# A change to a kernel

A Trainium2 kernel in raw Bass. Each change is traced through the code before it is run; then its result is given, and at the end why.

## The inputs

From the reference program:

~~~python
D_MODEL = 1024
BATCH = 1
SEQ = 512
DEPTH = 2
HEAD_DIM = 64
N_TOK_HEADS = 12
TOK_W = N_TOK_HEADS * HEAD_DIM
N_MEM_HEADS = 4
MEM_W = N_MEM_HEADS * HEAD_DIM
MIX_W = TOK_W + MEM_W
N_MEM = 256
Q_BLOCK = 128
DECAY_LORA = 64
AAA_LORA = 64
GATE_LORA = 128
RWKV_SHIFT_W = 3 * TOK_W + DECAY_LORA + AAA_LORA + GATE_LORA
RWKV_IN_W = RWKV_SHIFT_W + MEM_W
FOX_IN_W = 4 * TOK_W + N_TOK_HEADS + MEM_W
N_EXPERTS = 64
TOP_K = 6
D_EXPERT = 256
D_SHARED = 256
ROUTED_SCALE = 2.5
EXPERT_BLOCK = 128
N_FOX_LAYERS = (DEPTH + 1) // 2
N_RWKV_LAYERS = DEPTH // 2
DEEPNORM_ALPHA = (2 * DEPTH) ** 0.25
DEEPNORM_BETA = (8 * DEPTH) ** -0.25
LN_EPS = 1e-5
GN_EPS = 64e-5
kernel_name = 'hybrid_fox_rwkv7_memxattn_moe_deepnorm'
~~~

## The kernel

This version passes the check below. Parts that the changes do not touch are left out, as marked.

~~~python
from contextlib import ExitStack
import numpy as np
import concourse.bass as bass
from concourse import mybir
F32, BF16, F16, I32, U32 = mybir.dt.float32, mybir.dt.bfloat16, mybir.dt.float16, mybir.dt.int32, mybir.dt.uint32
ALU, ACT, AX = mybir.AluOpType, mybir.ActivationFunctionType, mybir.AxisListType
P = 128
D = 1024
T = 512
NT = T // P
KD = D // P
DEPTH = 2
HD = 64
NH = 12
NMH = 4
TOKW = NH * HD
MEMW = NMH * HD
NMEM = 256
E = 64
# ... lines 20 to 31 left out
BY_VECTOR = 2
BY_TENSOR = TOPK - BY_VECTOR
FIXED = 4
ROUNDS = 5
HALF = (PAIRS - 2) // ROUNDS // 2
ROUTED_SCALE = 2.5
ALPHA = (2 * DEPTH) ** 0.25
LN_EPS = 1e-5
# ... lines 40 to 45 stand in the diff
    def __init__(self, eng, sem, start=0):
        self.eng, self.sem, self.n = eng, sem, start
    def inc(self, ins):
        ins.then_inc(self.sem, 1)
        self.n = self.n + 1
        return ins
    def __call__(self, ins):
        self.inc(ins)
        self.eng.wait_ge(self.sem, self.n)
# ... lines 55 to 58 left out
    def sem(self, name):
        self.sems.append(self.nc.alloc_semaphore(name=name))
        return self.sems[-1]
# ... lines 62 to 69 left out
def constants(K, scope):
    nc = K.nc
    def sb(name, shape, dt=F32):
        return scope.enter_context(nc.sbuf_tensor(name, shape, dt))
    K.ident = sb("ident", [P, P])
    K.before = sb("before", [P, P], BF16)
    K.ident16 = sb("ident16", [P, P], BF16)
    K.causal = sb("causal", [P, P], BF16)
    K.upto = sb("upto_f32", [P, P])
    K.ones = sb("ones_f32", [P, P])
    K.heads = sb("heads", [P, P])
    K.masks4 = sb("masks4", [P, 4 * P], BF16)
    K.level = sb("level", [P, 7, P], BF16)
    K.blocks = sb("blocks", [P, P // BW, BW], BF16)
    K.ones16 = sb("ones16", [P, P], BF16)
    K.iota_e = sb("iota_e", [P, E])
    K.iota_s = sb("iota_s", [P, LEVELS, 2, SLOTS], F16)
    K.even = sb("even", [P, MAX_PASSES // 2])
    K.iota_j = sb("iota_j", [P, TOPK])
    K.levels = sb("levels", [P, EXTRA])
    K.rev_e = sb("rev_e", [P, E])
    K.rev_col = sb("rev_col", [P, 1])
    K.rank_at = sb("rank_at", [P, E])
    K.is_sorted = sb("is_sorted", [P, 1])
    K.fixed_rank = sb("fixed_rank", [P, 1])
    K.e_col16 = sb("e_col16", [P, 1], BF16)
    K.slot_cols = sb("slot_cols", [P, NT, PAIRS, 4], BF16)
    K.rank = sb("rank", [P, NT, E])
    K.gates = sb("gates", [P, NT, TOPK])
    K.plan_pair = sb("plan_pair", [1, MAX_PASSES + 4], I32)
    K.plan_level = sb("plan_level", [1, MAX_PASSES + 4], I32)
    K.plan_slot = sb("plan_slot", [1, MAX_PASSES + 4], I32)
    K.plan_turn = sb("plan_turn", [1, MAX_PASSES + 4], I32)
    K.plan_end = sb("plan_end", [1, PAIRS], I32)
    K.plan_turns = sb("plan_turns", [1, 1], I32)
    K.plan_expert = sb("plan_expert", [1, E], I32)
    scratch = sb("iota_scratch", [P, T // 2], I32)
    K.constants_made = scope.enter_context(nc.semaphore("constants_made"))
    ranked = K.rank_at[:, 4:E].rearrange("p (i j k) -> p i j k", i=ROUNDS, k=2)
    def make(pool):
        step = Chain(pool, K.constants_made)
        step.inc(pool.memset(K.ident[:], 0.0))
        step.inc(pool.memset(K.before[:], 1.0))
        step.inc(pool.memset(K.ones16[:], 1.0))
        step.inc(pool.memset(K.ident16[:], 0.0))
        step.inc(pool.memset(K.causal[:], 0.0))
        step.inc(pool.memset(K.upto[:], 1.0))
        step.inc(pool.memset(K.ones[:], 1.0))
        step.inc(pool.memset(K.rank[:], -1.0))
        step(pool.memset(K.slot_cols[:], 0.0))
        step.inc(pool.affine_select(out=K.ident[:], in_=K.ident[:], compare_op=ALU.not_equal, fill=1.0, base=0,
                                    pattern=[[-1, P]], channel_multiplier=1))
        K.ident_made = step.n
        step.inc(pool.affine_select(out=K.ident16[:], in_=K.ident16[:], compare_op=ALU.not_equal, fill=1.0, base=0,
                                    pattern=[[-1, P]], channel_multiplier=1))
        step.inc(pool.affine_select(out=K.causal[:], in_=K.causal[:], compare_op=ALU.is_ge, fill=-1e30, base=0,
                                    pattern=[[-1, P]], channel_multiplier=1))
        step.inc(pool.affine_select(out=K.upto[:], in_=K.upto[:], compare_op=ALU.is_ge, fill=0.0, base=0,
                                    pattern=[[1, P]], channel_multiplier=-1))
        step.inc(pool.affine_select(out=K.before[:], in_=K.before[:], compare_op=ALU.is_ge, fill=0.0, base=-1,
                                    pattern=[[1, P]], channel_multiplier=-1))
        for dst, pattern, base, mult in (
# ... lines 132 to 139 left out
            n = int(np.prod(dst.shape[1:]))
            made = scratch[:, 0:n]
            step(pool.iota(made, pattern=pattern, base=base, channel_multiplier=mult))
            if len(dst.shape) == 3:
                made = made.rearrange("p (l s) -> p l s", l=dst.shape[1])
            elif len(dst.shape) == 4:
                made = made.rearrange("p (i j k) -> p i j k", i=dst.shape[1], k=dst.shape[3])
            step(pool.tensor_copy(dst, made))
# ... lines 148 to 162 left out
        for lv in range(6, -1, -1):
            below = K.level[:, lv - 1, :] if lv else K.ident[:]
            step(pool.tensor_tensor(K.level[:, lv, :], K.level[:, lv, :], below, ALU.subtract))
# ... lines 166 to 171 left out
        K.all_made = step.n
    return make
class FirstPass:
    def __init__(self, K, L, scope):
        def sb(name, shape, dt):
            return scope.enter_context(K.nc.sbuf_tensor(f"first_{name}{L}", shape, dt, side="right"))
        def sem(name):
            return scope.enter_context(K.nc.semaphore(f"first_{name}{L}"))
        self.K = K
# ... lines 181 to 187 left out
        K = self.K
# ... lines 189 to 208 left out
        K = self.K
# ... lines 210 to 216 left out
class SharedExpert:
    def __init__(self, K, L):
# ... lines 219 to 221 left out
        self.src = K.in_["w_sh_down"][L].rearrange("(j p) d -> p j d", p=P)
# ... lines 223 to 228 left out
        self.loaded = scope.enter_context(K.nc.semaphore(f"w_shd{L}_loaded"))
# ... lines 230 to 233 left out
    def load_down(self, eng, room):
        self.w = room.rearrange("p (j d) -> p j d", j=2)
        eng.dma_start(self.w, self.src).then_inc(self.loaded, 16)
def routed_experts_tables(K, L, shared):
    nc, X, XT, ident = K.nc, K.X, K.XT, K.ident
    B = K.banks
    with Phase(nc) as scope:
        def sb(name, shape, dt=F32):
            return scope.enter_context(nc.sbuf_tensor(f"{name}{L}", shape, dt))
        def sem(name):
            return scope.sem(f"route{L}_{name}")
# ... lines 245 to 282 left out
        with nc.Block() as block:
# ... lines 284 to 344 left out
            def _(act):
                act.activation(negexp[:], B[2][:, 0:NT * E].rearrange("p (t e) -> p t e", t=NT), ACT.Exp, scale=-1.0).then_inc(negexp_done, 1)
                for j in range(2):
                    act.wait_ge(sh_gu, j + 1)
                    act.activation(sh_e[:, j, :], B[j][:], ACT.Sigmoid).then_inc(sh_exp, 1)
            @block.vector
            def _(dve):
# ... lines 352 to 391 left out
                at = B[4][:, 0:NT * E].rearrange("p (t e) -> p t e", t=NT)
# ... lines 393 to 440 left out
def load_expert(K, sp, L, e, slot, a, m, third=None):
    name = ("w_exp_gate", "w_exp_up", "w_exp_down")[m]
    src = K.in_[name].rearrange("l e r c -> (l e) r c")[bass.ds(L * E + e, 1)]
    src = src.rearrange("e (p k) f -> p (e k f)", p=P)
    sp.dma_start(third[m][a] if slot == 2 else K.W[:, slot, a, m, :], src).then_inc((K.w_gate, K.w_up, K.w_dn)[m][slot], 16)
def expert_loop(K, L, shared, out=None, next_weights=None):
    nc, B, ident = K.nc, K.banks, K.ident
    with Phase(nc) as scope:
        def sb(name, shape, dt=F32):
            return scope.enter_context(nc.sbuf_tensor(f"{name}{L}", shape, dt))
        def sem(name):
            return scope.sem(f"experts{L}_{name}")
# ... lines 453 to 535 left out
        def keep_xt(eng, s, n, half):
            eng.wait_ge(x_turned, 2 * n + 1 + half)
            dst = xt_room[:, (2 + s) * D + half * 512:(2 + s) * D + half * 512 + 512]
# ... lines 539 to 571 left out
        def down(pe, n, turn, w):
# ... lines 573 to 576 left out
            for half in range(2):
                for j in range(2):
                    for a in range(2):
                        at = j * D + half * 512
# ... lines 581 to 583 left out
        def keep_y(eng, s, n, half):
            wait_from(eng, stored[s], through(n - 2, s))
            eng.wait_ge(down_done, 2 * n + 1 + half)
            dst = y[s][:, half * 512:half * 512 + 512]
            if half == 0:
                eng.activation(dst, B[5][:], ACT.Copy).then_inc(y_a, 1)
            else:
                eng.tensor_copy(dst, B[6][:]).then_inc(y_d, 1)
# ... lines 592 to 726 left out
class Combination:
    def __init__(self, K, L, scope, shared, out, next_weights, room):
        def sem(name):
            return scope.sem(f"combine{L}_{name}")
        self.K, self.shared, self.out, self.next_weights = K, shared, out, next_weights
# ... lines 732 to 748 left out
        K, ln = self.K, self.ln
# ... lines 750 to 758 left out
    def products(self, pe):
        B, shared = self.K.banks, self.shared
        pe.wait_ge(shared.loaded, 16)
# ... lines 762 to 784 left out
    def sums(self, dve):
        K, X, B = self.K, self.K.X, self.K.banks
        step = Chain(dve, self.added)
# ... lines 788 to 803 left out
    def scale(self, act):
        K = self.K
        for t in range(NT):
            for j in range(BY_TENSOR):
                act.activation(self.diagonal[:, t, j, :], K.ident[:], ACT.Copy,
                               scale=K.gates[:, t, BY_VECTOR + j:BY_VECTOR + j + 1]).then_inc(self.diagonals, 1)
# ... lines 810 to 815 left out
class LayerNorm:
    def __init__(self, K, scope, name, g, b, room=None):
        nc = K.nc
        self.src = (g, b)
# ... lines 820 to 827 left out
        self.loaded = scope.sem(f"{name}_loaded")
# ... lines 829 to 832 left out
    def load(self, eng):
        for dst, src in zip((self.g, self.b), self.src):
            eng.dma_start(dst[:], src.broadcast_to([P, D])).then_inc(self.loaded, 16)
    def normalize(self, dve, x, t):
        step = Chain(dve, self.steps, t * 3)
# ... lines 838 to 842 left out
        if t == 0:
            dve.wait_ge(self.loaded, 32)
        ins = dve.scalar_tensor_tensor(x, x, self.mv[:, 0:1], self.g[:], ALU.subtract, ALU.mult)
# ... lines 846 to 853 left out
class TileTurner:
    def __init__(self, K, scope, name, banks):
        self.K, self.banks = K, banks
# ... lines 857 to 859 left out
    def turn(self, pe, ln, t):
# ... lines 861 to 863 left out
        for half in range(2):
            bank = self.banks[2 * t + half]
            for q in range(4):
                last = pe.transpose(bank[:, q * P:(q + 1) * P], self.K.Xk[:, t, 4 * half + q, :], self.K.ident[:])
            last.then_inc(self.turned, 1)
    def parts(self, t, half):
        dst = self.K.XT[:, 4 * half:4 * half + 4, t * P:(t + 1) * P]
        return dst, self.banks[2 * t + half][:].rearrange("p (q t) -> p q t", q=4)
    def copy(self, act, t):
        for half in range(2 if t < NT - 1 else 1):
            act.wait_ge(self.turned, 2 * t + half + 1)
            act.activation(*self.parts(t, half), ACT.Copy).then_inc(self.by_act, 1)
# ... lines 876 to 882 left out
class Turner:
    def __init__(self, K, scope, name, src, dst, n_tiles, n_blocks=KD, n_banks=4):
        self.n_banks = n_banks
        self.K, self.dst, self.n_tiles, self.n_blocks, self.src = K, dst, n_tiles, n_blocks, src
# ... lines 887 to 889 left out
    def turn(self, pe):
        for k in range(self.n_blocks):
            if k >= 4:
                pe.wait_ge(self.by_dve if k % 2 else self.by_act, (k - 4) // 2 + 1)
            for t in range(self.n_tiles):
                last = pe.transpose(self.K.banks[k % self.n_banks][:, t * P:(t + 1) * P], self.src[:, t, k, :], self.K.ident[:])
            last.then_inc(self.turned, 1)
    def turn_by_tiles(self, pe, tile_loaded):
        for t in range(self.n_tiles):
            pe.wait_ge(tile_loaded[t], 16)
            for k in range(self.n_blocks):
                ins = pe.transpose(self.K.banks[k][:, t * P:(t + 1) * P], self.src[:, t, k, :], self.K.ident[:])
                if t == self.n_tiles - 1:
                    ins.then_inc(self.turned, 1)
    def copy_even(self, act):
        for k in range(0, self.n_blocks, 2):
            act.wait_ge(self.turned, k + 1)
            act.activation(self.dst[:, k, :], self.K.banks[k % self.n_banks][:, 0:self.n_tiles * P], ACT.Copy).then_inc(self.by_act, 1)
    def copy_odd(self, dve):
        for k in range(1, self.n_blocks, 2):
            dve.wait_ge(self.turned, k + 1)
            dve.tensor_copy(self.dst[:, k, :], self.K.banks[k % self.n_banks][:, 0:self.n_tiles * P]).then_inc(self.by_dve, 1)
    def await_block(self, eng, k):
        eng.wait_ge(self.by_dve if k % 2 else self.by_act, k // 2 + 1)
    def await_all(self, eng):
        eng.wait_ge(self.by_act, self.n_blocks // 2)
        eng.wait_ge(self.by_dve, self.n_blocks // 2)
WC = 256
def fox_layer(K, L, j, make_constants):
    nc, B, arena = K.nc, K.banks, K.arena
    at = [0]
    def carve(parts, shape):
        n = int(np.prod(shape))
        view = arena[0:parts, at[0]:at[0] + n]
        at[0] += n
        return view.rearrange("p (a b) -> p a b", a=shape[0])
    qT = carve(P, (NH // 2, T))
    kT = carve(P, (NH // 2, T))
    v = carve(P, (NT, TOKW))
    sgT = carve(P, (TOKW // P, T))
    qmT = carve(P, (NMH // 2, T))
# ... lines 931 to 937 stand in the diff
    MT = room[:, NM * D:NM * D + KD * NMEM].rearrange("p (k t) -> p k t", k=KD)
    w_in = K.in_["fox_w_in"][j].rearrange("(p k) n -> p k n", k=KD)
    mem_room = ExitStack()
    K.k_memT = mem_room.enter_context(nc.sbuf_tensor("k_memT", [P, NMH // 2, NMEM], F32, side="right"))
    c_parts = mem_room.enter_context(nc.sbuf_tensor("c_parts", [P, NH // 2, T], BF16, side="right"))
    K.v_mem = mem_room.enter_context(nc.sbuf_tensor("v_mem", [P, NMEM // P, MEMW], F32, side="right"))
    with Phase(nc) as scope:
        def sb(name, shape, dt=F32):
# ... lines 946 to 952 stand in the diff
        fl = room[0:NH, NM * D:NM * D + T]
        cT = sb("foxcT", [NH, T])
        chunks = [("q", c) for c in range(3)] + [("k", c) for c in range(3)] + [("v", c) for c in range(3)] \
            + [("g", c) for c in range(3)] + [("m", 0)]
        first_col = {"q": 0, "k": TOKW, "v": 2 * TOKW, "g": 3 * TOKW, "m": 4 * TOKW + NH}
        turner = Turner(K, scope, "fox_turn", K.X[:].rearrange("p t (q k) -> p t k q", k=KD), K.XT, NT, n_banks=KD)
        x_loaded = [sem(f"x_loaded{t}") for t in range(NT)]
        loaded = [sem(f"loaded{s}") for s in range(NB)]
        loaded_f, made, kept_a, kept_d = sem("loaded_f"), sem("made"), sem("kept_a"), sem("kept_d")
        f_made, f_steps, f_act, c_kept, c_moved = (sem(n) for n in ("f_made", "f_steps", "f_act", "c_kept", "c_moved"))
        ones_row = sem("ones_row")
        part = [sb(f"fox_part{i}", [NH, T], BF16) for i in range(3)]
        ln = LayerNorm(K, scope, "mem_ln", K.in_["mem_ln_g"].rearrange("(a d) -> a d", a=1),
                       K.in_["mem_ln_b"].rearrange("(a d) -> a d", a=1))
        mem_turner = Turner(K, scope, "mem_turn", M.rearrange("p t (q k) -> p t k q", k=KD), MT, NM)
# ... lines 968 to 973 stand in the diff
                for t in range(NT):
                    sp.dma_start(K.X[:, t, :], K.in_["x"][0, t * P:(t + 1) * P, :]).then_inc(x_loaded[t], 16)
                sp.dma_start(wf[:], w_in[:, :, 4 * TOKW:4 * TOKW + NH]).then_inc(loaded_f, 16)
                sp.dma_start(bf[:], K.in_["fox_b_f"][j].rearrange("(h a) -> h a", a=1)).then_inc(loaded_f, 16)
                for n, (kind, c) in enumerate(chunks):
                    if n == 1:
                        sp.dma_start(M, K.in_["mem"][0].rearrange("(t p) d -> p t d", p=P)).then_inc(loaded_mem, 16)
                        ln.load(sp)
                    if n == NB:
                        sp.dma_start(w_mem, K.in_["w_mem_kv"].rearrange("(p k) n -> p k n", k=KD)).then_inc(loaded_kv, 16)
# ... lines 984 to 990 stand in the diff
                sp.wait_ge(ones_row, 1)
                for i in range(3):
                    for e in range(2):
                        sp.dma_start(c_parts[HD * e + i:HD * e + i + 1].rearrange("p h t -> p (h t)"), part[i][e:NH:2, :]).then_inc(c_moved, 16)
                sp.wait_ge(c_moved, 16 * 6)
            @block.gpsimd
            def _(pool):
# ... lines 998 to 1005 stand in the diff
                for k in range(KD):
                    turner.await_block(pe, k)
                    last = pe.matmul(B[0][0:NH, :], wf[:, k, :], K.XT[:, k, :], start=(k == 0), stop=(k == KD - 1))
                last.then_inc(f_made, 1)
                for n, (kind, c) in enumerate(chunks):
                    if kind in "KV":
                        pe.wait_ge(loaded_kv, 16)
# ... lines 1013 to 1022 stand in the diff
                                                 start=(k == 0), stop=(k == KD - 1))
                        elif kind == "V":
# ... lines 1025 to 1031 stand in the diff
                        else:
                            for t in range(2):
                                for k in range(KD):
                                    tt = 2 * o + t
                                    last = pe.matmul(bank[:, t * WC:(t + 1) * WC], K.XT[:, k, tt * P:(tt + 1) * P], wc[n % NB][:, k, :],
# ... lines 1037 to 1075 stand in the diff
                        act.wait_ge(f_steps, 2)
                        act.activation(cT[:], cT[:], ACT.Exp, scale=-1.0).then_inc(f_act, 1)
# ... lines 1078 to 1093 stand in the diff
                        dve.wait_ge(f_made, 1)
                        step(dve.tensor_scalar(fl, B[0][0:NH, :], bf[:], None, ALU.add))
                        step(dve.scalar_tensor_tensor(cT[:], fl, -1.0, fl, ALU.mult, ALU.max))
                        dve.wait_ge(f_act, 1)
                        step(dve.tensor_scalar_add(cT[:], cT[:], 1.0))
                        dve.wait_ge(f_act, 2)
                        step(dve.scalar_tensor_tensor(fl, fl, 0.0, cT[:], ALU.min, ALU.subtract))
                    if n == 2:
# ... lines 1102 to 1104 left out
                        step(dve.tensor_tensor(cT[:], cT[:], part[0][:], ALU.subtract))
                        step(dve.tensor_copy(part[1][:], cT[:]))
                        step(dve.tensor_tensor(cT[:], cT[:], part[1][:], ALU.subtract))
                        dve.tensor_copy(part[2][:], cT[:]).then_inc(c_kept, 1)
    pairs = [("tok", i) for i in range(NH // 2)] + [("mem", i) for i in range(NMH // 2)]
    with ExitStack() as scope:
        w_out = OutWeights(K, scope, L)
        with Phase(nc) as att_scope:
            att = attention(K, L, att_scope, pairs, dict(qT=qT, kT=kT, v=v, sgT=sgT, qmT=qmT, probT=probT, prob=prob, bias=c_parts), w_out)
# ... lines 1114 to 1133 left out
class BlockSolver:
    def __init__(self, K, sems, name, heads):
        self.K, self.heads, self.name = K, heads, name
        self.rows = (heads.stop - heads.start) * NT * BLOCKS
        self.stored, self.loaded, self.steps, self.solved = (
            sems.sem(f"solver_{x}{name}") for x in ("stored", "loaded", "steps", "solved"))
    def take_room(self, scope, n_room=None):
        def sb(n, size):
            return scope.enter_context(self.K.nc.sbuf_tensor(f"solver_{n}{self.name}", [P, size], F32, side="right"))
# ... lines 1143 to 1151 left out
    def load(self, sp):
        sp.wait_ge(self.stored, 16 * BLOCKS)
        sp.dma_start(self.n, self.K.blocks_in[self.heads].rearrange("h c b r k -> (h c b) r k")).then_inc(self.loaded, 16)
    def store(self, sp):
        sp.wait_ge(self.solved, 1)
        for i, h in enumerate(range(self.heads.start, self.heads.stop)):
            sp.dma_start(self.K.blocks_out[:, :, :, h, :].rearrange("c b r k -> (c b) r k"),
                         self.w[i * NT * BLOCKS:(i + 1) * NT * BLOCKS]).then_inc(self.K.solved_stored, 16)
    def solve(self, eng):
        step = Chain(eng, self.steps)
# ... lines 1162 to 1164 left out
        eng.wait_ge(self.loaded, 16)
        for t in range(BW - 1, 0, -1):
# ... lines 1167 to 1174 left out
            yield
class Bases:
    def __init__(self, K, R, sems):
        self.K, self.R = K, R
        self.loaded = [sems.sem(f"base_loaded{c}") for c in range(NT)]
        self.turned, self.made = sems.sem("base_turned"), sems.sem("base_made")
    def load(self, sp):
        sp.wait_ge(self.K.solved_stored, 16 * NH)
        for c in range(NT):
            sp.dma_start(self.K.XT[:, 0:GROUPS, c * P:(c + 1) * P],
                         self.K.blocks_out[c].rearrange("b r h k -> (b r) (h k)").rearrange("p (g x) -> p g x", g=GROUPS)).then_inc(self.loaded[c], 16)
    def turn(self, dve, c):
        dve.wait_ge(self.loaded[c], 16)
        for g in range(GROUPS):
            last = dve.transpose(self.K.XT[:, GROUPS + g, c * P:(c + 1) * P], self.K.XT[:, g, c * P:(c + 1) * P])
        last.then_inc(self.turned, 1)
    def expand(self, pool, n, c, g):
        wide = [P, GH, BLOCKS, BW]
        dst = self.R.Tm if n else self.R.W[:, (c % 2) * NH:(c % 2 + 1) * NH, :]
        src = self.K.XT[:, n * GROUPS + g, c * P:(c + 1) * P].rearrange("p (h k) -> p h k", h=GH)
        pool.tensor_tensor(dst[:, GH * g:GH * g + GH, :].rearrange("p h (b k) -> p h b k", b=BLOCKS), src.unsqueeze(2).to_broadcast(wide),
                           self.K.blocks[:].unsqueeze(1).to_broadcast(wide), ALU.mult).then_inc(self.made, 1)
def attention(K, L, scope, pairs, d, w_out, solvers=None, bases=None, first_chunk=None):
    nc, B = K.nc, K.banks
    def sb(nm, shape, dt=F32):
        return scope.enter_context(nc.sbuf_tensor(f"att{L}_{nm}", shape, dt))
    def sem(nm):
        return scope.sem(f"att{L}_{nm}")
    units = [(j, t, e) for j in range(len(pairs)) for t in range(NT) for e in range(2)]
    N, NP, PER = len(units), len(pairs), 2 * NT
    BUFS, AHEAD = 4, 3
    blocks = max(NT if kind == "tok" else NMEM // P for kind, i in pairs)
# ... lines 1207 to 1212 left out
    scored, maxed, exped, inverted, normed, turned, kept, weighed, out = (
        sem(n) for n in ("scored", "maxed", "exped", "inverted", "normed", "turned", "kept", "weighed", "out"))
    steps = sem("steps")
    def n_blocks(n):
        j, t, e = units[n]
        return t + 1 if pairs[j][0] == "tok" else NMEM // P
# ... lines 1219 to 1221 left out
    def sync(sp):
# ... lines 1223 to 1228 left out
        else:
            w_out.load(sp)
            sp.dma_start(K.k_kept, K.k_memT[:]).then_inc(K.mem_stored, 16)
            sp.dma_start(K.v_kept, K.v_mem[:]).then_inc(K.mem_stored, 16)
# ... lines 1233 to 1241 left out
    def tensor(pe):
        def scores(n):
            j, t, e = units[n]
            kind, i = pairs[j]
# ... lines 1246 to 1249 left out
            if kind == "tok":
# ... lines 1251 to 1255 left out
                for rows, bank in halves:
                    pe.matmul(bank[:, t * P:(t + 1) * P], K.ident16[:], K.causal[:], start=False, stop=True, skip_group_check=True).then_inc(scored, 1)
            else:
                for rows, bank in halves:
                    pe.matmul(bank[:, 0:w], d["qmT"][rows, i, t * P:(t + 1) * P], K.k_memT[rows, i, :], start=True, stop=True).then_inc(scored, 1)
        def turn(n):
            pe.wait_ge(normed, n + 1)
            if n >= 2:
                pe.wait_ge(kept, n - 1)
# ... lines 1265 to 1267 left out
        def weigh(j, b):
            kind, i = pairs[j]
            if b == 0:
                pe.wait_ge(kept, PER * (j + 1))
# ... lines 1272 to 1293 left out
        if first_chunk is not None:
            pe.wait_ge(kept, N)
            pe.wait_ge(out, NP)
            first_chunk.products(pe)
    def scalar(act):
        for n in range(N + AHEAD):
# ... lines 1300 to 1306 left out
            if solvers is not None and 1 <= n <= N:
# ... lines 1308 to 1310 left out
                act.activation(pr, pr, ACT.Copy, scale=inv[:, m % BUFS:m % BUFS + 1]).then_inc(normed, 1)
            if n >= AHEAD:
# ... lines 1313 to 1318 left out
                act.activation(probT[j % 2][:, e, 0:nb, t * P:(t + 1) * P],
                               B[4 + m % 2][:, 0:nb * P].rearrange("p (b q) -> p b q", b=nb), ACT.Copy).then_inc(kept, 1)
        if first_chunk is not None:
            first_chunk.keep(act)
    def vector(dve):
        step = Chain(dve, steps)
        def leave(j):
            kind, i = pairs[j]
            dve.wait_ge(weighed, j + 1)
            o = B[6 + j % 2][:]
            if kind == "tok":
                dve.tensor_tensor(K.XT[:, i, :], o, d["sgT"][:, i, :], ALU.mult).then_inc(out, 1)
            else:
                dve.tensor_copy(K.XT[:, TOKW // P + i, :], o).then_inc(out, 1)
        pieces = solvers[1].solve(dve) if solvers is not None else iter(())
        for n in range(N + 1):
# ... lines 1335 to 1355 left out
            j, at = divmod(n - AHEAD - 2 - NT, PER)
# ... lines 1357 to 1368 left out
class OutWeights:
    places = ()
    def __init__(self, K, scope, L):
        self.src = K.in_["w_out"][L].rearrange("(k p) n -> p k n", p=P)
        self.tile = scope.enter_context(K.nc.sbuf_tensor(f"w_out{L}", [P, KD, D], F32))
        self.loaded = scope.enter_context(K.nc.semaphore(f"w_out{L}_loaded"))
    def load(self, eng):
        eng.dma_start(self.tile[:], self.src).then_inc(self.loaded, 16)
    def part(self, k, n):
        return self.tile[:, k, n * 512:(n + 1) * 512]
class LateOutWeights:
    ORDER = (6, 7, 0, 1, 2, 3, 4, 5)
    BANKS = (0, 1, 2, 7, 5, 6, 3, 4)
    places = ((0, 1, 0), (0, 1, 1), (0, 1, 2), (1, 0, 1), (1, 0, 2))
    def __init__(self, K, scope, L, first_six, last_two):
        self.K = K
        self.src = K.in_["w_out"][L].rearrange("(k p) n -> p k n", p=P)
        self.first_six, self.last_two = first_six, last_two
        self.loaded = {k: scope.enter_context(K.nc.semaphore(f"w_out{L}_rows{k}_loaded")) for k in (6, 0, 2, 4)}
    def load_two(self, eng, k):
        room, at = (self.last_two, k - 6) if k >= 6 else (self.first_six, k)
        eng.dma_start(room[:, at:at + 2, :], self.src[:, k:k + 2, :]).then_inc(self.loaded[k], 16)
    def part(self, k, n):
        room, at = (self.last_two, k - 6) if k >= 6 else (self.first_six, k)
        return room[:, at, n * 512:(n + 1) * 512]
    def await_two(self, pe, k):
        pe.wait_ge(self.loaded[k], 16)
# ... lines 1396 to 1398 left out
def output_projection(K, L, w_out, shared, tiles_ready=0):
    nc, B, X = K.nc, K.banks, K.X
    with Phase(nc) as scope:
# ... lines 1402 to 1408 left out
        made, added = (scope.sem(f"outp{L}_{n}") for n in ("made", "added"))
        with nc.Block() as block:
            @block.sync
            def _(sp):
# ... lines 1413 to 1417 left out
                if later:
                    sp.wait_ge(made, 2 * (NT - tiles_ready))
# ... lines 1420 to 1425 left out
            def _(pe):
# ... lines 1427 to 1433 left out
                if tiles_ready:
                    for t in range(tiles_ready, NT):
                        for n in range(2):
                            for k in w_out.ORDER:
                                last = w_out.product(pe, t, n, k)
                            last.then_inc(made, 1)
# ... lines 1440 to 1468 left out
            def _(dve):
                for t in range(NT):
                    for n in range(2):
# ... lines 1472 to 1475 left out
                        bank = B[w_out.BANKS[i] if tiles_ready else 4 + i % 4]
# ... lines 1477 to 1486 left out
GROUPS, GH = 3, 4
def rwkv_layer(K, L, j, finish_last):
    nc, B, arena = K.nc, K.banks, K.arena
    at = [0]
    def carve(parts, shape, start=None):
        n = int(np.prod(shape))
        s = at[0] if start is None else start
        if start is None:
            at[0] += n
        return arena[0:parts, s:s + n].rearrange("p (a b) -> p a b", a=shape[0])
# ... lines 1497 to 1500 left out
    R.kT = carve(P, (TILES, T))
    R.V = carve(P, (NT, TOKW))
    rk_at = at[0]
    R.tiles = carve(P, (2 * TILES, T))
    qmT = carve(P, (NMH, T))[:, 0:NMH // 2]
# ... lines 1506 to 1514 left out
    with ExitStack() as outer:
        def sbo(name, shape, dt=F32):
            return outer.enter_context(nc.sbuf_tensor(f"rwkv_{name}", shape, dt))
# ... lines 1518 to 1522 left out
        with Phase(nc) as scope:
            def sb(name, shape, dt=F32):
                return scope.enter_context(nc.sbuf_tensor(f"rwkv_{name}", shape, dt))
# ... lines 1526 to 1528 left out
            K.k_memT = outer.enter_context(nc.sbuf_tensor("k_memT_back", [P, NMH // 2, NMEM], F32, side="right"))
            K.v_mem = outer.enter_context(nc.sbuf_tensor("v_mem_back", [P, NMEM // P, MEMW], F32, side="right"))
# ... lines 1531 to 1533 left out
        pairs = [("mem", i) for i in range(NMH // 2)]
# ... lines 1535 to 1544 left out
class RwkvWeights:
    def __init__(self, K, scope, R, j):
        flat, at = K.room_flat, [0]
        def carve(parts, n):
            at[0] += n
            return flat[0:parts, at[0] - n:at[0]]
        self.I, self.R, self.j = K.in_, R, j
        self.src = K.in_["rwkv_w_in"][j].rearrange("(p k) n -> p k n", k=KD)
# ... lines 1553 to 1555 left out
        self.loaded = [scope.sem(f"rin_loaded{s}") for s in range(WBUFS)]
# ... lines 1557 to 1561 left out
        I, j = self.I, self.j
# ... lines 1563 to 1568 left out
        for src, o in vectors:
# ... lines 1570 to 1572 left out
def rwkv_inputs(K, R, j, weights, qmT, solvers, sems):
    nc, B = K.nc, K.banks
    with ExitStack() as scope:
        def sb(name, shape, dt=F32):
            return scope.enter_context(nc.sbuf_tensor(f"rin_{name}", shape, dt))
        def sem(name):
            return sems.sem(f"rin_{name}")
        wc, loaded, small = weights.tiles, weights.loaded, weights.small
# ... lines 1581 to 1594 left out
        made, copied, mixed, steps, vec_t, vec_k, zeroed, bent, gated = (
            sem(n) for n in ("made", "copied", "mixed", "steps", "vec_t", "vec_k", "zeroed", "bent", "gated"))
# ... lines 1597 to 1615 left out
        with nc.Block() as block:
# ... lines 1617 to 1779 left out
            def _(dve):
                step = Chain(dve, steps)
                def mix(i):
                    dve.wait_ge(copied, i + 1)
                    hi, dst = h[i % 2], dests[i]
# ... lines 1785 to 1845 left out
def rwkv_chunks(K, R, j, bases, solvers, attend, w_out):
    nc, B = K.nc, K.banks
    with Phase(nc) as scope:
        def sb(name, shape, dt=F32):
            return scope.enter_context(nc.sbuf_tensor(f"rck_{name}", shape, dt))
        def sem(name):
            return scope.sem(f"rck_{name}")
        W = [R.W[:, s * NH:(s + 1) * NH, :] for s in range(2)]
        Tm, Xm, QT5, QT6 = R.Tm, R.Xm, R.QT5, R.QT6
        A = sb("A", [P, NH, 3 * P])
        loaded, base_made = sem("loaded"), bases.made
# ... lines 1857 to 1896 left out
        def l_products(pe, n):
# ... lines 1898 to 1901 left out
            for q0 in (0, 2):
                for h0 in range(l_banks[q0][1].start, l_banks[q0][1].stop, 2):
                    for e in range(2):
                        i, p = heads(h0 + e)
                        at = (h0 // 2) % 4
# ... lines 1907 to 1909 left out
        def a_products(pe, n, h0):
# ... lines 1911 to 1918 left out
            for part in range(2):
                for h in (h0, h0 + 1):
                    i, p = heads(h)
                    src, cols, ar = ((R.bT, slice(0, P), slice(P, 2 * P)), (R.kT, slice(P, 3 * P), slice(0, 2 * P)))[part]
# ... lines 1923 to 1945 left out
        def keep_l(dve, n):
            for q, (bank, hs) in enumerate(l_banks):
                dve.wait_ge(l_made, 2 * n + q // 2 + 1)
                nh = len(range(hs.start, hs.stop, 2))
                src = B[bank][:, 0:nh * P].rearrange("p (h t) -> p h t", h=nh)
# ... lines 1951 to 1971 left out
        first_chunk.keep = lambda act: keep_tokens(act, 0)
# ... lines 1973 to 1975 left out
        def carve(shape):
            n = int(np.prod(shape))
            room[0] += n
            return K.room_flat[:, room[0] - n:room[0]].rearrange("p (a b) -> p a b", a=shape[0])
# ... lines 1980 to 1983 left out
        S = [solvers[s].w_room[:, TILES * P:TILES * (P + HD)].rearrange("p (i d) -> p i d", i=TILES) for s in range(2)]
# ... lines 1985 to 1991 left out
        with nc.Block() as block:
# ... lines 1993 to 2267 left out
            def _(dve):
                def add_tw5(n, q):
                    hs = group(q // 2)
                    dst = (Tm if q % 2 == 0 else W[n % 2])[:, hs, :]
                    dve.wait_ge(tw_made, 2 * GROUPS * n + (q // 2) * 2 + 2)
                    dve.tensor_tensor(dst, dst, bank4(q % GROUPS), ALU.add).then_inc(tw_kept, 1)
                def add_w6(n, g):
                    dst = W[n % 2][:, group(g), :]
# ... lines 2276 to 2348 left out
def shared_state(nc, scope, ins):
    def sb(name, shape, dt=F32):
        return scope.enter_context(nc.sbuf_tensor(name, shape, dt))
    def sem(name):
        return scope.enter_context(nc.semaphore(name))
    K = Names()
    K.nc, K.in_ = nc, ins
    K.banks = [scope.enter_context(nc.psum_tensor(f"bank{i}", [P, 512], F32)) for i in range(8)]
    K.X = sb("X", [P, NT, D])
    K.XT = sb("XT", [P, KD, T])
    K.Xk = K.X[:].rearrange("p t (q k) -> p t k q", k=KD)
    K.W = sb("W", [P, 2, 2, 3, KD * FE])
    K.arena = K.W[:].rearrange("p a b c d -> p (a b c d)")
    K.room = sb("room", [P, 2, KD * FE])
    K.room_flat = K.room[:].rearrange("p a n -> p (a n)")
    K.k_kept = nc.dram_tensor("k_kept", [P, NMH // 2, NMEM], F32).ap()
    K.v_kept = nc.dram_tensor("v_kept", [P, NMEM // P, MEMW], F32).ap()
    K.mem_stored, K.mem_back = sem("mem_stored"), sem("mem_back")
    K.x_rows = nc.dram_tensor("x_rows", [T, D], F32).ap()
    K.y_rows = nc.dram_tensor("y_rows", [TOPK * T, D], F32).ap()
    K.blocks_in = nc.dram_tensor("blocks_in", [NH, NT, BLOCKS, BW, BW], F32).ap()
    K.blocks_out = nc.dram_tensor("blocks_out", [NT, BLOCKS, BW, NH, BW], F32).ap()
    K.solved_stored = sem("solved_stored")
    K.w_gate = [sem(f"w_gate{s}") for s in range(WSLOTS)]
    K.w_up = [sem(f"w_up{s}") for s in range(WSLOTS)]
    K.w_dn = [sem(f"w_dn{s}") for s in range(WSLOTS)]
    K.x_stored, K.out_stored = sem("x_stored"), sem("out_stored")
# ... lines 2376 to 2378 left out
        K = shared_state(nc, scope, ins)
# ... lines 2380 to 2408 left out
~~~

## The check

Each version is built for the chip and then run in the instruction-level simulator with its race detector on. The run must end, and the outputs must be finite and agree with the reference within bounds. A version can fail by a data race, a semaphore race, a deadlock, NaN or inf, wrong values, a read of memory that it has not written, or a refusal by the build. The simulator fills memory that was never written with NaN and refuses most reads of bytes that still belong to an earlier tile.

## Change 1, to the kernel above

~~~diff
--- before.py
+++ after.py
@@ -40,6 +40,8 @@
 BW = 32
 BLOCKS = P // BW
 GN_EPS = 64e-5
+HALF_K = KD // 2
+HALF_T = T // 2
 class Names:
     pass
 class Chain:
@@ -931,7 +933,8 @@
     probT = carve(P, (2 * NT, T)).rearrange("p (e b) t -> p e b t", e=2)
     w_mem = carve(P, (KD, 2 * MEMW))
     prob = [w_mem.rearrange("p k n -> p (k n)")[:, s * T:(s + 1) * T] for s in range(4)]
-    at[0] -= KD * 2 * MEMW
+    x_sums = carve(P, (3 * HALF_K, HALF_T))
+    at[0] -= 3 * HALF_K * HALF_T + KD * 2 * MEMW
     room = arena[:, at[0] - NT * D:at[0]]
     NM = NMEM // P
     M = room[:, 0:NM * D].rearrange("p (t d) -> p t d", t=NM)
@@ -946,7 +949,7 @@
             return scope.enter_context(nc.sbuf_tensor(name, shape, dt))
         def sem(name):
             return scope.sem(f"foxin_{name}")
-        NB = 4
+        NB = 3
         wc = [K.room[:, s, :].rearrange("p (k n) -> p k n", k=KD) if s < 2 else sb(f"foxw{s}", [P, KD, WC])[:] for s in range(NB)]
         wf = sb("foxwf", [P, KD, NH])
         bf = sb("foxbf", [NH, 1])
@@ -968,6 +971,23 @@
         loaded_mem, loaded_kv = sem("loaded_mem"), sem("loaded_kv")
         chunks += [("K", 0), ("V", 0)]
         MEM_AT = 8
+        more_x = sb("fox_more_x", [P, 2 * HALF_K, HALF_T])
+        sum_x = [x_sums[:, HALF_K * i:HALF_K * (i + 1), :] for i in range(3)] + [more_x[:, HALF_K * i:HALF_K * (i + 1), :] for i in range(2)]
+        sum_w = sb("fox_sum_w", [P, 5, HALF_K, P])
+        x_summed, w_summed, joins, seeded = sem("x_summed"), sem("w_summed"), sem("joins"), sem("seeded")
+        seven = [n for n, (kind, c) in enumerate(chunks) if kind in "qkgm" and n >= 2]
+        def made_by(n):
+            return sum(7 if i in seven else 2 for i in range(n))
+        def kept_by_act(n):
+            return sum(i not in seven for i in range(n))
+        def bank_of(n, o):
+            return B[4 * (1 - n % 2) + 2 + o]
+        def product_of(n, m):
+            return B[4 * (1 - n % 2) + m // 2][:, HALF_T * (m % 2):HALF_T * (m % 2 + 1)]
+        def x_part(k, t):
+            return K.XT[:, HALF_K * k:HALF_K * (k + 1), HALF_T * t:HALF_T * (t + 1)]
+        def w_part(n, o, k):
+            return wc[n % NB][:, HALF_K * k:HALF_K * (k + 1), o * P:(o + 1) * P]
         with nc.Block() as block:
             @block.sync
             def _(sp):
@@ -984,7 +1004,7 @@
                     if kind in "KV":
                         continue
                     if n >= NB:
-                        sp.wait_ge(made, 2 * (n - NB + 1))
+                        sp.wait_ge(made, made_by(n - NB + 1))
                     c0 = first_col[kind] + c * WC
                     sp.dma_start(wc[n % NB], w_in[:, :, c0:c0 + WC]).then_inc(loaded[n % NB], 16)
                 sp.wait_ge(c_kept, 1)
@@ -998,8 +1018,27 @@
                 make_constants(pool)
                 pool.memset(c_parts[:], 0.0).then_inc(ones_row, 1)
                 pool.wait_ge(ones_row, 1)
+                for i, n in enumerate(seven):
+                    pool.wait_ge(loaded[n % NB], 16 * (n // NB + 1))
+                    for q, (one, two, op) in enumerate((((1, 0), (1, 1), ALU.add), ((0, 0), (0, 1), ALU.add), ((0, 0), (1, 1), ALU.add),
+                                                        ((1, 0), (0, 0), ALU.subtract), ((0, 1), (1, 1), ALU.subtract))):
+                        if i:
+                            pool.wait_ge(made, made_by(seven[i - 1]) + q + 3)
+                        pool.tensor_tensor(sum_w[:, q], w_part(n, *one), w_part(n, *two), op).then_inc(w_summed, 1)
             @block.tensor
             def _(pe):
+                def seven_products(n):
+                    i = seven.index(n)
+                    pe.wait_ge(x_summed, 5)
+                    pe.wait_ge(f_steps, 1)
+                    pairs = ((w_part(n, 0, 0), sum_x[0]), (w_part(n, 1, 1), sum_x[1]), (sum_w[:, 0], x_part(0, 0)), (sum_w[:, 1], x_part(1, 1)),
+                             (sum_w[:, 2], sum_x[2]), (sum_w[:, 3], sum_x[3]), (sum_w[:, 4], sum_x[4]))
+                    for m, (w, x) in enumerate(pairs):
+                        if m >= 2:
+                            pe.wait_ge(w_summed, 5 * i + m - 1)
+                        for k in range(HALF_K):
+                            last = pe.matmul(product_of(n, m), w[:, k, :], x[:, k, :], start=(k == 0), stop=(k == HALF_K - 1))
+                        last.then_inc(made, 1)
                 pe.wait_ge(K.constants_made, K.ident_made)
                 turner.turn_by_tiles(pe, x_loaded)
                 pe.wait_ge(loaded_f, 32)
@@ -1013,10 +1052,16 @@
                         mem_turner.await_all(pe)
                     else:
                         pe.wait_ge(loaded[n % NB], 16 * (n // NB + 1))
+                    if n >= 2:
+                        pe.wait_ge(kept_a, kept_by_act(n - 1))
+                        pe.wait_ge(kept_d, n - 1)
+                    if n == MEM_AT + 1:
+                        mem_turner.await_all(pe)
+                    if n in seven:
+                        seven_products(n)
+                        continue
                     for o in range(2):
-                        bank = B[4 + (2 * n + o) % 4]
-                        if n >= 2:
-                            pe.wait_ge(kept_a if o == 0 else kept_d, n - 1)
+                        bank = bank_of(n, o)
                         if kind == "K":
                             for k in range(KD):
                                 last = pe.matmul(bank[:, 0:NMEM], w_mem[:, k, o * P:(o + 1) * P], MT[:, k, :],
@@ -1025,7 +1070,7 @@
                             for k in range(KD):
                                 last = pe.matmul(bank[:, 0:MEMW], MT[:, k, o * P:(o + 1) * P], w_mem[:, k, MEMW:2 * MEMW],
                                                  start=(k == 0), stop=(k == KD - 1))
-                        elif kind in "qkmg":
+                        elif kind == "q":
                             for k in range(KD):
                                 last = pe.matmul(bank[:], wc[n % NB][:, k, o * P:(o + 1) * P], K.XT[:, k, :],
                                                  start=(k == 0), stop=(k == KD - 1))
@@ -1037,39 +1082,64 @@
                                                      start=(k == 0), stop=(k == KD - 1))
                         last.then_inc(made, 1)
                     if n == MEM_AT:
+                        pe.wait_ge(kept_a, kept_by_act(n))
+                        pe.wait_ge(kept_d, n)
                         pe.wait_ge(ln.done, 2 * NM)
                         pe.wait_ge(c_kept, 1)
                         mem_turner.turn(pe)
-            def keep(eng, o, is_act, kept):
-                for n, (kind, c) in enumerate(chunks):
-                    eng.wait_ge(made, 2 * n + 1 + o)
-                    bank = B[4 + (2 * n + o) % 4]
-                    if kind in "qkm":
-                        dst = {"q": qT, "k": kT, "m": qmT}[kind]
-                        scale = 1.0 if kind == "k" else HD ** -0.5
-                        out = dst[:, 2 * c + o, :]
-                        last = eng.activation(out, bank[:], ACT.Copy, scale=scale) if is_act else eng.tensor_scalar_mul(out, bank[:], scale)
-                    elif kind == "K":
-                        out, src = K.k_memT[:, o, :], bank[:, 0:NMEM]
-                        last = eng.activation(out, src, ACT.Copy) if is_act else eng.tensor_copy(out, src)
-                    elif kind == "V":
-                        out, src = K.v_mem[:, o, :], bank[:, 0:MEMW]
-                        last = eng.activation(out, src, ACT.Copy) if is_act else eng.tensor_copy(out, src)
-                    elif kind == "g":
-                        dst = sgT[:, 2 * c + o, :]
-                        last = eng.activation(dst, bank[:], ACT.Sigmoid) if is_act else eng.tensor_copy(dst, bank[:])
-                    else:
-                        dst = v[:, 2 * o:2 * o + 2, c * WC:(c + 1) * WC]
-                        src = bank[:].rearrange("p (t c) -> p t c", t=2)
-                        last = eng.activation(dst, src, ACT.Copy) if is_act else eng.tensor_copy(dst, src)
-                    last.then_inc(kept, 1)
-                    yield n
+            def keep(eng, n, o, is_act, kept):
+                kind, c = chunks[n]
+                eng.wait_ge(made, made_by(n) + 1 + o)
+                bank = bank_of(n, o)
+                if kind == "q":
+                    out, src, scale = qT[:, 2 * c + o, :], bank[:], HD ** -0.5
+                elif kind == "K":
+                    out, src, scale = K.k_memT[:, o, :], bank[:, 0:NMEM], 1.0
+                elif kind == "V":
+                    out, src, scale = K.v_mem[:, o, :], bank[:, 0:MEMW], 1.0
+                else:
+                    out, src, scale = v[:, 2 * o:2 * o + 2, c * WC:(c + 1) * WC], bank[:].rearrange("p (t c) -> p t c", t=2), 1.0
+                last = eng.activation(out, src, ACT.Copy, scale=scale) if is_act else eng.tensor_scalar_mul(out, src, scale)
+                last.then_inc(kept, 1)
+            def joined(n):
+                kind, c = chunks[n]
+                return {"q": qT, "k": kT, "m": qmT, "g": sgT}[kind][:, 2 * c:2 * c + 2, :]
+            def quarters(n):
+                return [[joined(n)[:, o, HALF_T * t:HALF_T * (t + 1)] for t in range(2)] for o in range(2)]
+            def join(dve, step, n):
+                m3, m4, m2, m5, m1, m6, m7 = (product_of(n, m) for m in range(7))
+                (c11, c12), (c21, c22) = quarters(n)
+                dve.wait_ge(made, made_by(n) + 4)
+                seeds = 4 * seven.index(n)
+                dve.wait_ge(seeded, seeds + 2)
+                step.inc(dve.tensor_tensor(c12, c12, m5, ALU.add))
+                step.inc(dve.tensor_tensor(c21, c21, m4, ALU.add))
+                dve.wait_ge(seeded, seeds + 4)
+                step.inc(dve.tensor_tensor(c11, c11, m4, ALU.add))
+                step(dve.tensor_tensor(c22, c22, m1, ALU.add))
+                step.inc(dve.tensor_tensor(c11, c11, m5, ALU.subtract))
+                step(dve.tensor_tensor(c22, c22, m2, ALU.subtract))
+                dve.wait_ge(made, made_by(n + 1))
+                dve.tensor_tensor(c11, c11, m7, ALU.add)
+                dve.tensor_tensor(c22, c22, m3, ALU.add).then_inc(kept_d, 1)
+            def seed(act, n):
+                (c11, c12), (c21, c22) = quarters(n)
+                for out, m in ((c12, 0), (c21, 2), (c11, 4), (c22, 5)):
+                    act.wait_ge(made, made_by(n) + m + 1)
+                    act.activation(out, product_of(n, m), ACT.Copy).then_inc(seeded, 1)
             @block.scalar
             def _(act):
                 turner.copy_even(act)
                 for t in range(NM):
                     ln.root(act, t)
-                for n in keep(act, 0, True, kept_a):
+                for n, (kind, c) in enumerate(chunks):
+                    if n not in seven:
+                        keep(act, n, 0, True, kept_a)
+                    else:
+                        seed(act, n)
+                    if n in seven and kind != "k":
+                        act.wait_ge(kept_d, n + 1)
+                        act.activation(joined(n), joined(n), ACT.Sigmoid if kind == "g" else ACT.Copy, scale=1.0 if kind == "g" else HD ** -0.5)
                     if n == MEM_AT:
                         mem_turner.copy_even(act)
                     if n == 0:
@@ -1078,16 +1148,23 @@
                     if n == 1:
                         act.wait_ge(f_steps, 3)
                         act.activation(cT[:], cT[:], ACT.Ln).then_inc(f_act, 1)
-                act.wait_ge(kept_d, len(chunks))
-                act.activation(sgT[:, 1::2, :], sgT[:, 1::2, :], ACT.Sigmoid)
             @block.vector
             def _(dve):
                 step = Chain(dve, f_steps)
                 turner.copy_odd(dve)
+                turner.await_all(dve)
+                for i, (one, two, op) in enumerate((((0, 1), (1, 1), ALU.subtract), ((1, 0), (0, 0), ALU.subtract), ((0, 0), (1, 1), ALU.add),
+                                                    ((0, 0), (0, 1), ALU.add), ((1, 0), (1, 1), ALU.add))):
+                    dve.tensor_tensor(sum_x[i], x_part(*one), x_part(*two), op).then_inc(x_summed, 1)
                 dve.wait_ge(loaded_mem, 16)
                 for t in range(NM):
                     ln.normalize(dve, M[:, t, :], t)
-                for n in keep(dve, 1, False, kept_d):
+                join_step = Chain(dve, joins)
+                for n, (kind, c) in enumerate(chunks):
+                    if n in seven:
+                        join(dve, join_step, n)
+                    else:
+                        keep(dve, n, 1, False, kept_d)
                     if n == MEM_AT:
                         mem_turner.copy_odd(dve)
                     if n == 0:
~~~

### Trace

1. The hunks, in order.
- `HALF_K` = 4 and `HALF_T` = 256.
- `x_sums` is carved in the arena after `w_mem`.
- `NB` goes from 4 to 3, so weight slots rotate by 3.
- New SBUF `more_x` and `sum_w`; new semaphores `x_summed`, `w_summed`, `joins`, `seeded`; helpers `made_by`, `kept_by_act`, `bank_of`, `product_of`.
- The sync wait on `made` is re-counted.
- Pool forms weight sums.
- PE gets `seven_products`, new keep waits and a new wait before the memory transposes.
- `keep` is per chunk; `join` (DVE) and `seed` (ACT) are new. The last sigmoid over `sgT[:, 1::2]` goes.
- DVE forms `sum_x`.

2. Arena. `K.W` holds 12 * 2048 = 24576 floats. qT, kT, v and sgT take 3072 each, qmT 1024 (13312); probT 4096 (17408), w_mem 4096 (21504), x_sums 3072 (24576), an exact fit. After `at[0] -= 3072 + 4096` the cursor is 17408, so `room` is still probT's 4096 floats. M, MT and `fl` miss x_sums.

3. SBUF space. The phase loses foxw3 (8192 B) and gains more_x (8192) and sum_w (5*4*128*4 = 10240). X, XT, W and room are 147456. Printed constants of known size are about 10506, without iota_s. The sum is about 208500 B plus iota_s, even, levels and the plan rows, whose sizes rest on left-out lines, and small statistics. The Trainium skill (SBUF) gives about 208 KiB, 212992 B, usable. The margin is thin but positive on printed sizes; the remainder cannot be formed.

4. Algebra. With A[o,k] = W[k,o]^T, products 0..6 are m3 = A11(B12-B22), m4 = A22(B21-B11), m2 = (A21+A22)B11, m5 = (A11+A12)B22, m1, m6 = (A21-A11)(B11+B12), m7 = (A12-A22)(B21+B22). `sum_x` and `sum_w` indices match these. `join` forms c12 = m3+m5, c21 = m2+m4, c11 = m1+m4-m5+m7, c22 = m6+m1-m2+m3. This is Strassen's scheme, so values are right; q and m scaling and g's sigmoid follow in ACT.

5. Counts. `seven` = 2,3,4,5,9,10,11,12. made_by(2) = 4, made_by(3) = 11, made_by(6) = 32. Sync at n=3 waits made 2 (slot 0 read by n=0), at n=5 waits 11 (all of n=2). Could Pool still be reading that slot? Product 6 waited `w_summed` 5, so Pool's five reads are done. For n=12, slot 0, Pool waits loaded[0] >= 80: loads 0,3,6,9,12, five of them. `sum_w[q]` is rewritten after `made_by(prev) + q + 3`, which is product q+2, its reader.

6. Bank reuse between chunks. Even n use B4..B7, odd n B0..B3. At n=3, B0 held the forget product; `pe.wait_ge(f_steps, 1)` follows DVE's read of it. For n >= 2, `kept_by_act(n - 1)` and `kept_d` n-1 cover chunk n-2; for a seven chunk, kept_d also follows its seeds through the `seeded` waits. At n=8, kept_d 8 and kept_a 4 free B0..B3 for the memory transposes; n=9 waits `mem_turner.await_all(pe)` before writing them. V at n=14 waits for chunk 12.

7. Deadlock. PE n=2 waits x_summed 5, f_steps 1 and chunk 0's keeps. DVE makes sum_x before the norm, whose loads sync issues at n=1. DVE's wait for f_act 2 is met by ACT after chunk 1's half, which PE makes without those waits. ACT at n=2 waits kept_d 3, and DVE needs only its four seeds and made 11. No cycle shows in the printed lines.

8. `join` on DVE. Each tensor_tensor takes one PSUM input and one SBUF input, so the operands are legal. Dependent c11 and c22 updates are separated by `step(...)`, which waits on its own count. The last c11 add carries no increment, but c22's add after it on the strict-FIFO engine carries kept_d, the same form as the single increment on the last transpose in `Bases.turn`.

9. Two products in one bank. `product_of` puts m = 0,1 in one bank, 2,3 in the next, 4,5 in the third. Does start=True on m=1 harm m=0? Product 0's four accumulations are over by then; clearing bits leaves its data, so the value stands.

10. Who reads a bank while PE fills its other half? Take n=2, made_by 4. PE writes product 0 to B4[:, 0:256] and increments made to 5. For m=1 no wait applies (`if m >= 2`), so its four matmuls go straight into B4[:, 256:512], after which made is 6. ACT's first seed waits `made_by(n) + m + 1` = 5 and runs `act.activation(out, product_of(n, m), ACT.Copy)` on B4[:, 0:256]. Nothing orders that read against product 1: PE waits on nothing from `seeded`, and ACT does not wait for 6.

11. The Trainium skill (PSUM) states that a TensorE write and a ScalarE read of one bank and quadrant at once raise PSUM_COLLISION even at disjoint columns, and that a semaphore must guard by bank. Both accesses cover all 128 partitions. The same holds for the seed of m=2 (made 7) against product 3 in B5, and m=4 (made 9) against product 5 in B6, where only a Pool wait may hold PE back for a time; it orders nothing with ACT. The seed of m=5 is clear of it, since product 6 has B7 alone.

12. DVE's part of this question. It reads products 1 and 3 after made +4 and seeded +2, when PE is past B4 and B5 and ACT has left them. It reads product 4 after seeded +4, with B6 complete. So the conflict is ACT's alone. The removed code read a bank only after both halves of a v chunk were in, since `made` rose after the whole bank.

13. Weighing. The algebra, slot counts, bank turnover and waits for progress hold. SBUF space is tight with some sizes unseen. The fault met first is at chunk 2: the seed of product 0 reads B4 while product 1 is written there, with no wait between. A PSUM bank conflict is the forecast; the remaining doubt is whether disjoint halves are reported.

Verdict before the run: it fails with a data race (chance of passing: 27 in 100).

### Result

The version failed with a data race.

~~~text
PsumBankConflict: PSUM bank conflict (core 0): Activation READ(bank4) and the earlier PE WRITE(bank4) both use PSUM bank 4, partitions 0-31, and nothing orders them: the earlier instruction is PE instruction #80 and engine Activation is only synchronized with PE instructions through #76.
Prior Instruction I-468 :  PE Matmult out=[dt.float32@bank4_set+256:[[512, 128], [1, 256]]] in=[dt.float32@W_set+23296:[[24576, 128], [1, 256]], dt.float32@foxw2_set+1920:[[2048, 128], [1, 128]]] start_tensor_calc=False stop_tensor_calc=True tile_size=(128, 128) tile_position=(0, 0)  update:S[foxin_made]++1
Current Instruction I-956 : ACT Activation wait:S[foxin_made]>=5 out=[dt.float32@W_set+2304:[[24576, 128], [1, 256]]] in=[dt.float32@bank4_set:[[512, 128], [1, 256]], 0, 1, 0] func=ActivationFunctionType.Copy  update:S[foxin_seeded]++1
~~~

## Trying a fix

Steps 10 and 11 found this: I-956 is the seed of product 0, waiting `foxin_made` >= 5, and I-468 is product 1's last matmul (PE #80, bank 4, +256). Each seed must wait for its whole bank; the m=2 and m=4 seeds share the slip.

~~~diff
--- before.py
+++ after.py
@@ -1126,5 +1126,5 @@
                 (c11, c12), (c21, c22) = quarters(n)
                 for out, m in ((c12, 0), (c21, 2), (c11, 4), (c22, 5)):
-                    act.wait_ge(made, made_by(n) + m + 1)
+                    act.wait_ge(made, made_by(n) + 2 * (m // 2) + 2)
                     act.activation(out, product_of(n, m), ACT.Copy).then_inc(seeded, 1)
             @block.scalar
~~~

The four seeds now wait for 2, 4, 6 and 6 products of their chunk, so PE has left each bank before ACT reads it. No product of the same chunk depends on a seed, so no cycle appears. `join` needs no new wait: `seeded` still separates ACT from DVE, and `kept_d` guards reuse two chunks later. No space is added. The remaining risk is a fault hidden in later chunks or left-out lines. Chance of passing: 86 in 100.

The patched version passed the check.

The patched version passed, so no fault showed behind the first; it was not run on a chip. The patch cures the fault: each seed now waits for every product of its bank. It gives up only ACT's reading of a half-filled bank; the m=5 seed's count is unchanged. The code shows another place: PE could wait on `seeded` before products 1, 3 and 5. That order was not tried.

## Why change 1 failed

The deciding rule stands in the Trainium skill's PSUM page and in the message: accesses by two engines to one bank and quadrant must be ordered, whatever the columns. Before the change each `(n, o)` had one bank and one count, `made` at `2 * n + 1 + o`, raised by the bank's last matmul. On a chip. If the two accesses overlap, the page's measurements give PSUM_COLLISION and wrong data read.

The trace in hindsight. The forecast was right, and steps 10 and 11 decided it with the exact pair, count and bank. Steps 2 and 5 hold as recounted: the arena total 24576, `made_by` 4, 11 and 32, and the 80 on slot 0.

Step 3 rests partly on left-out lines: its 10506 is reached only with PAIRS = 32, which is not printed. Since the failing version built and ran, space is settled. Step 8 closes c11's uncounted last write by FIFO order and a likeness to `Bases.turn`; the patched version keeps that form and passes, which settles only the simulator's view.

Step 13's doubt "whether disjoint halves are reported" is settled: they are.

To carry over. When a change packs two matmul products into one PSUM bank, check that every access by another engine is ordered against both products wherever they share a 32-partition quadrant, whatever the columns. Either the reader waits for the last product written there, or the later product waits for the reader.
